# A change to a kernel

A Trainium2 kernel in Tile. Each change is traced through the code before it is run; then its result is given, and at the end why.

## The inputs

From the reference program:

~~~python
D_MODEL = 1024
BATCH = 1
SEQ = 256
DEPTH = 2
CHUNK = 64
Q_BLOCK = 128
EPS = 1e-6
MAX_OFFSET = 4096
HG_HEADS = 4
HG_DK = 128
HG_DV = 128
HG_WIDTH = HG_HEADS * HG_DV
MLA_HEADS = 8
MLA_NOPE = 64
MLA_ROPE = 32
MLA_V = 64
MLA_Q_LORA = 384
MLA_KV_LORA = 256
MLA_DQK = MLA_NOPE + MLA_ROPE
MLA_WIDTH = MLA_HEADS * MLA_V
ROPE_BASE = 10000.0
N_EXPERTS = 16
N_GROUPS = 4
EXPERTS_PER_GROUP = N_EXPERTS // N_GROUPS
TOPK_GROUPS = 1
TOP_K = 2
D_EXPERT = 512
IN_SIZES = (HG_HEADS * HG_DK,
            HG_HEADS * HG_DK,
            HG_HEADS * HG_DV,
            HG_WIDTH,
            MLA_Q_LORA,
            MLA_KV_LORA,
            MLA_ROPE,
            2 * D_MODEL)
IN_COLS = int(sum(IN_SIZES))
IN_SPLITS = tuple(int(v) for v in np.cumsum(IN_SIZES)[:-1])
GRID_W = 64
CTX_LEN = 256
N_MIXERS = 4
BLOCK = 128
WINDOW = 128
WIN_HEADS = 16
WIN_KV = 4
WIN_HD = 64
AX_HEADS = 8
AX_KV = 2
AX_HD = 128
ML_HEADS = 4
ML_DK = 128
ML_DV = 256
ML_CHUNK = 128
D_FF = 2816
def setup_inputs(seed=0):
    out = dict(first_inputs(seed))
    for name, value in second_inputs(seed + 1).items():
        if name != "x":
            out[name + "_2"] = value
    return out
def setup_inputs(seed=0):
    import zlib
    import numpy as np
    out = dict(_drawn_inputs(seed))
    spreads = {}
    factors = {'norm1_g': 3.889,
     'hg_lb_logits': 3.277,
     'hg_norm_g': 3.274,
     'q_norm_g': 3.676,
     'kv_norm_g': 5.863,
     'win_q_norm_2': 8.0,
     'win_k_norm_2': 8.0,
     'win_sink_2': 8.0}
    for name, (base, spread) in spreads.items():
        noise = np.random.default_rng([zlib.crc32(name.encode()), seed]).standard_normal(out[name].shape)
        drawn = base * np.exp(spread * noise) if base else spread * noise
        out[name] = jnp.asarray(drawn.astype(out[name].dtype))
    for name, factor in factors.items():
        out[name] = (out[name] * factor).astype(out[name].dtype)
    return out
~~~

## The kernel

This version passes the check below. Parts that the changes do not touch are left out, as marked.

~~~python
from contextlib import ExitStack, contextmanager, nullcontext
import numpy as np
import concourse.bass as bass
import concourse.tile as tile
from concourse import mybir
from concourse._compat import with_exitstack
F32 = mybir.dt.float32
F32R = mybir.dt.float32r
BF = mybir.dt.bfloat16
I32 = mybir.dt.int32
AF = mybir.ActivationFunctionType
OP = mybir.AluOpType
AX = mybir.AxisListType
PSUM = bass.MemoryType.PSUM
D = 1024
T = 256
KD = D // 128
EPS = 1e-6
NE = 16
SL = 64
# ... lines 21 to 43 left out
        at = sum(x.shape[1] for x in parts)
# ... lines 45 to 58 left out
        same = p[:, None] // m == p[None, :] // m
# ... lines 60 to 87 left out
def tile_kernel(ctx, tc, A, out, dbg=None, stop=None):
    nc = tc.nc
    uid = [0]
    def nm(p="t"):
        uid[0] += 1
        return f"{p}_{uid[0]}"
    def pool(name, bufs=1, space=None, es=ctx, side=None):
        kw = dict(name=name, bufs=bufs)
        if side:
            kw["side"] = side
        if space is not None:
            kw["space"] = space
        return es.enter_context(tc.tile_pool(reuse_waits="tile", **kw))
# ... lines 101 to 104 left out
    ring = pool("ring", bufs=6)
    def ctile(shape, dt=F32, name=None):
        n = name or nm("c")
        return const.tile(shape, dt, name=n, tag=n)
    V, S, G, PE = nc.vector, nc.scalar, nc.gpsimd, nc.tensor
# ... lines 110 to 121 left out
    def widen(es, n):
        ext = pool(nm("ringx"), n, es=es)
        rings.extend([ext] * n)
        es.callback(lambda: [rings.remove(ext) for _ in range(n)])
    def load_w(src, r0, kc, c0, n, q=None):
# ... lines 127 to 135 left out
    cst = ctile([128, _TABLES["tables"].shape[1]], name="cst")
# ... lines 137 to 140 left out
    xtok = [wtile(1, D)[:, 0] for _ in range(2)]
# ... lines 142 to 145 left out
    for i, rows in enumerate(_ROWS):
        n = sum(r for _, r in rows)
# ... lines 148 to 151 left out
    def stage_rows(i, st, queue):
        at = 0
        for name, r in _ROWS[i]:
            if ":" in name:
                base, off = name.split(":")
                flat = A[base].rearrange("l k (n p) -> (l k n) p", p=128)
                src = flat[int(off):int(off) + r]
            else:
                a = A[name]
                pat = {1: "(n p) -> n p", 2: "l (n p) -> (l n) p", 3: "l k (n p) -> (l k n) p"}[len(a.shape)]
                src = a.rearrange(pat, p=128)
            queue.dma_start(st[at:at + r], src)
            at += r
    tp_es = ExitStack()
    tp = pool("trig", 1, es=tp_es)
    first = [tp.tile([128, 128], F32, name=f"stage{i}") for i in range(2)]
    for i in range(2):
        stage_rows(i, first[i], nc.scalar)
    posi = tp.tile([128, T], I32, name="posi")
    nc.scalar.dma_start(posi, A["positions"][0:1, :].to_broadcast([128, T]))
# ... lines 172 to 180 left out
    def later_rows():
        nc.sync.dma_start(rbias, A["router_bias"][None, :].to_broadcast([128, NE]))
        nc.sync.dma_start(sink, A["win_sink_2"].to_broadcast([128, 16]))
# ... lines 184 to 187 left out
    ident = C("ident")
# ... lines 189 to 194 left out
    xT = ctile([128, KD, T], name="xT")
# ... lines 196 to 203 left out
    def sigmoid_(dst, x):
        S.activation(dst, x, AF.Exp, scale=-1.0)
        S.activation(dst, dst, AF.Ln, bias=1.0)
        S.activation(dst, dst, AF.Exp, scale=-1.0)
    flip = [0]
    def evac(dst, src):
        flip[0] ^= 1
        if flip[0]:
            V.tensor_copy(dst, src)
        else:
            S.copy(dst, src)
# ... lines 215 to 221 left out
    def put_cols(pp, i, st):
        n, c0 = stage[i]
        ps = pp.tile([128, 512], F32, name=nm("ps"), tag="ps")
        PE.transpose(ps[:, :n], st[:n], ident[:n, :n])
# ... lines 226 to 228 left out
    put_cols(par, 0, first[0])
# ... lines 230 to 233 left out
    for b, at, v in ((0, SLOTS - 1, 0), (1, SLOTS - 1, 1), (1, SLOTS + 15, 2)):
        V.tensor_copy(crep[b][:, :, at], cact[:, 8 * v:8 * v + 8])
    for t in range(2):
        for g in range(2):
            ps = par.tile([128, 512], F32, name=nm("ps"), tag="ps")
            for k in range(4):
                PE.transpose(ps[:, 128 * k:128 * k + 128], xtok[t][:, 512 * g + 128 * k:512 * g + 128 * k + 128], ident)
            evac(xT[:, 4 * g:4 * g + 4, 128 * t:128 * t + 128], ps.rearrange("p (k t) -> p k t", k=4))
    put_cols(par, 1, first[1])
# ... lines 243 to 252 left out
        V.tensor_scalar(n_, n_, 12582912.0, None, op0=OP.add)
        V.tensor_scalar(n_, n_, 12582912.0, None, op0=OP.subtract)
# ... lines 255 to 274 left out
    V.tensor_copy(identb, ident)
# ... lines 276 to 292 left out
    def ada_init(key):
        m = Obj()
        m.t = ctile([128, 2, 48], name=f"mod{key}")
        mods[key] = m
        return m
    def ada_group(key, js, P, sp):
# ... lines 299 to 304 left out
        ps = P.tile([128, 512], F32, name=nm("ps"), tag="ad")
# ... lines 306 to 311 left out
        S.copy(a, ps)
        p2 = P.tile([128, 4, 128], F32, name=nm("ps"), tag="ad")
        for b in range(4):
            PE.transpose(p2[:, b], a[:, 128 * b:128 * b + 128], ident)
# ... lines 316 to 321 left out
        done.update((key, j) for j in js)
    def mod(key, part, k, v=0):
        assert (key, 2 * part + k // 4) in done
        return mods[key].t[:, v, 8 * part + k:8 * part + k + 1]
    def gain(key, part, gname, goff, name, v=0, t=None, half=None):
# ... lines 327 to 330 left out
        ks = slice(4 * hs[0], 4 * hs[-1] + 4)
# ... lines 332 to 334 left out
    def rstd_of(sumps, n, dst):
        S.activation(dst, sumps, AF.Ln, scale=1.0 / n, bias=epsc[:dst.shape[0]])
        S.activation(dst, dst, AF.Exp, scale=-0.5)
# ... lines 338 to 343 left out
    class Stats:
        def __init__(self, pp, sq, at_once=False):
            self.ps = pp.tile([128, 512], F32, name=nm("ps"), tag="ps")
            self.sq, self.n, self.first = sq, 0, 0 if at_once else KD - 3
        def add(self, k):
# ... lines 349 to 351 left out
            after_square(S.activation(sq, xT[:, k], AF.Square))
            if 0 < n <= self.first:
                V.tensor_tensor(rnorm, rnorm, sq, OP.add)
            if n >= self.first:
                PE.matmul(self.ps[:, :T], ones, rnorm if n == self.first else sq, start=(n == self.first), stop=(n == KD - 1))
            if n == KD - 1:
                rstd_of(self.ps[:, :T], D, rnorm)
    def norm_stats(x, pp, sp, also):
        ps = pp.tile([128, 512], F32, name=nm("ps"), tag="ps")
# ... lines 361 to 365 left out
        r = sp.tile([128, T], F32, name=nm("rs"), tag="rs", bufs=1)
        rstd_of(ps[:, :T], D, r)
        return r
    def split_act(hi, lo, src, lo_eng=None):
        S.copy(hi, src)
        (lo_eng or V).tensor_tensor(lo, src, hi.bitcast(F32), OP.subtract)
    def norm_split(x, gn, sh, pp, sp, w, hh=None, hl=None, before=None, late=None, r=None):
# ... lines 373 to 381 left out
        if late is not None:
            r = norm_stats(x, pp, sp, lambda k: None)
# ... lines 384 to 393 left out
        if before is None:
            r = norm_stats(x, pp, sp, lambda k: V.tensor_scalar(w[k], x[:, k], gn[:, k:k + 1], None, op0=OP.mult))
        else:
            ps = pp.tile([128, 2, T], F32, name=nm("ps"), tag="ps")
# ... lines 398 to 404 left out
            r1 = sp.tile([128, T], F32, name=nm("r1"), tag="r1", bufs=1)
            r = sp.tile([128, T], F32, name=nm("rs"), tag="rs", bufs=1)
            rstd_of(ps[:, 0], D, r1)
            V.tensor_tensor(r, r1, r1, OP.mult)
            V.tensor_tensor(r, r, ps[:, 1], OP.mult)
            rstd_of(r, D, r)
# ... lines 411 to 421 left out
    def pair(hlp, shape):
        n = int(np.prod(shape))
        assert n <= 1024
        r = []
        for p in ("hi", "lo"):
            t = hlp.tile([128, 1024], F32R, name=nm(p), tag="hl")[:, :n]
            if len(shape) > 1:
                names = "abcd"[:len(shape)]
                t = t.rearrange("p (%s) -> p %s" % (" ".join(names), " ".join(names)), **dict(zip(names, shape)))
            r.append(t)
        return r
    def split_to(hi, lo, raw, lo_eng=None):
        S.copy(hi, raw)
        (lo_eng or V).tensor_tensor(lo, raw, hi.bitcast(F32), OP.subtract)
    def split_w(raw, hlp, kc, widths=(128, 128)):
        r, at = [], 0
# ... lines 438 to 446 left out
    def mm3(ps, wh, wl, ah, al, start, stop):
        PE.matmul(ps, wh, ah, start=start, stop=False, skip_group_check=True)
        PE.matmul(ps, wh, al, start=False, stop=False, skip_group_check=True)
        latest[0] = PE.matmul(ps, wl, ah, start=False, stop=stop, skip_group_check=True).ins
    def dense2(pp, ws, a, kc, k0=0, tag="mm"):
        ps = pp.tile([128, 2, T], F32, name=nm("mm"), tag=tag)
        for k in range(kc):
            for b, (wh, wl) in enumerate(ws):
                n = wh.shape[2]
                mm3(ps[:n, b], wh[:, k0 + k], wl[:, k0 + k], a[0](k), a[1](k), k == 0 and b == 0, k == kc - 1)
        return ps
    def dense_tok(pp, ws, hh, hl):
        ps = pp.tile([128, 2, 256], F32, name=nm("mm"), tag="mm")
        for k in range(KD):
            wh, wl = ws[k // 4]
            for t in range(2):
                ts = slice(128 * t, 128 * t + 128)
                mm3(ps[:, t], hh[:, k, ts], hl[:, k, ts], wh[:, k % 4], wl[:, k % 4], k == 0 and t == 0, k == KD - 1)
        return ps
    def weave(steps, fillers):
        fillers = list(fillers)
        for _ in steps:
# ... lines 469 to 472 left out
    def token_mix(l):
        key = (0, l)
        with ExitStack() as es:
            mix_es = ExitStack()
            sq_ = pool("tmq", 1, es=mix_es)
            half = pool("half", HALVES, es=es, side="right")
            hlp = pool("hl", 8, es=es, side="right")
            hp = pool("h", 1, es=es, side="right")
            sp_ = pool("tms", 1, es=es, side="right")
            mixing = ("z", "mk", "at", "st3", "t2", "kpe", "rq", "tb")
            bufs = {"t1": 6, "z": 6, "t2": 4, "ad": 1, "mk": 1, "at": 2, "st3": 2, "kpe": 1, "rq": 1, "tb": 1, "sm": 4}
            class SP:
                def tile(self, shape, dt, name=None, tag=None, bufs=None, bufs_=bufs):
                    tag = {"sq": "t1", "rs": "t1", "adas": "ad", "s2": "t2", "p": "t2", "pT": "t2", "adar": "sm"}.get(tag, tag)
                    return (sq_ if tag in mixing else sp_).tile(shape, dt, name=name, tag=tag, bufs=bufs_[tag])
            sp = SP()
            pp = pool("tmp", 1, PSUM, es)
            def H(shape=(128, 2, T), dt=F32):
                return half.tile(list(shape), dt, name=nm("half"), tag="half")
            class PP:
                def tile(self, shape, dt, name=None, tag=None):
                    return pp.tile(shape, dt, name=name, tag=tag, bufs={"ps": 1, "ad": 1, "mm": 3, "lv": 2, "o": 1}[tag])
            P = PP()
            cst1 = sq_.tile([128, _TABLES["tables1"].shape[1]], F32, name="cst1")
# ... lines 497 to 501 left out
            def bc2(x):
                return x[:, None, :].to_broadcast([x.shape[0], 2, T])
# ... lines 504 to 506 left out
            hl = hp.tile([128, KD, T], F32R, name="hl")
# ... lines 508 to 519 left out
            if l == 0:
                late = [H((128, 3, 128)) for _ in range(2)]
# ... lines 522 to 525 left out
            wt = [H() for _ in range(4)]
            norm_split(xT, None if l == 0 else gn1(), lambda k: mod(key, 0, k), P, sp, [wt[k // 2][:, k % 2] for k in range(KD)], hh, hl,
# ... lines 528 to 532 left out
            R = [Obj() for _ in range(2)]
# ... lines 534 to 556 left out
            def query(s):
# ... lines 558 to 570 left out
                V.tensor_tensor(kd.rearrange("p h (c t) -> p (h c) t", t=64), bl,
                                bl[:, :, 63:64].to_broadcast([128, 8, 64]), OP.subtract)
# ... lines 573 to 575 left out
            def value(s):
# ... lines 577 to 584 left out
                S.copy(r.vt, ps)
# ... lines 586 to 596 left out
            def states(s):
                r = R[s]
                ps = P.tile([128, 2, 2, 128], F32, name=nm("ps"), tag="ps")
                for t in range(2):
                    for i in range(2):
                        PE.transpose(ps[:, t, i], r.kd[:, i, 128 * t:128 * t + 128], ident)
# ... lines 603 to 606 left out
                at_ = [P.tile([128, 4, 128], F32, name=nm("lv"), tag="lv") for _ in range(2)]
                for i in range(2):
                    for c in range(3):
                        rw = slice(64 * (c % 2), 64 * (c % 2) + 64)
                        PE.matmul(at_[c % 2][:, 2 * (c // 2) + i], kdt[rw, c // 2, i], r.vt[rw, c // 2, 128 * i:128 * i + 128],
                                  start=(i == 0 and c < 2), stop=(i == 1), skip_group_check=True)
                S.copy(r.st[:, :, 0], at_[0][:, 0:2])
# ... lines 614 to 617 left out
            def decays(s):
                r = R[s]
                r.Z = []
                for m in (2, 4, 8, 16, 32, 64):
# ... lines 622 to 624 left out
                    V.tensor_tensor(zb, bb, bb[:, :, mh - 1:mh].to_broadcast([128, n, m]), OP.subtract)
# ... lines 626 to 631 left out
            def recur(s):
                r = R[s]
                po = P.tile([128, 2, T], F32, name=nm("o"), tag="o")
                for i in range(2):
                    for t in range(2):
                        ts = slice(128 * t, 128 * t + 128)
                        mk = sp.tile([128, 7, 128], F32, name=nm("mk"), tag="mk")
                        for j0, j1 in ((0, 4), (4, 7)):
                            ps = P.tile([128, 4, 128], F32, name=nm("lv"), tag="lv")
                            for j in range(j0, j1):
                                a_, b_ = (r.Z[j][:, i, ts], r.Z[j][:, i, ts]) if j < 6 else (r.kk[:, i, ts], r.q[:, i, ts])
                                PE.matmul(ps[:, j - j0], a_, b_, start=(j == j0), stop=(j == j1 - 1), skip_group_check=True)
                            V.tensor_tensor(mk[:, j0:j1], ps[:, :j1 - j0], lv[:, j0:j1], OP.mult)
                        at = sp.tile([128, 128], F32, name=nm("at"), tag="at")
                        V.tensor_reduce(at, mk.rearrange("p l t -> p t l"), axis=AX.X, op=OP.add)
                        o = po[:, i]
                        PE.matmul(o[:, ts], r.vt[:, t, 128 * i:128 * i + 128], at, start=(t == 0 and i == 0), stop=False, skip_group_check=True)
                        for c in (2 * t, 2 * t + 1):
                            if c:
                                cs = slice(64 * c, 64 * c + 64)
# ... lines 652 to 656 left out
                pn = P.tile([128, 2, T], F32, name=nm("ps"), tag="ps")
# ... lines 658 to 697 left out
                pq = P.tile([128, 2, T], F32, name=nm("ps"), tag="ps")
# ... lines 699 to 721 left out
            def keys_values():
                raw = load_w(A["w_kv_up"][l], 0, 2, 0, 1024)
                rv = raw.rearrange("p k (h d) -> p k h d", h=8)
                for s in range(2):
# ... lines 726 to 731 left out
                    for b in range(2):
                        kx = M.kx[2 * s + b] = H()
                        for r in (64, 96):
                            S.copy(kx[r:r + 32], M.kpe[r:r + 32, None, :].to_broadcast([32, 2, T]))
                        V.tensor_tensor(kx[0:64], ps[64 * b:64 * b + 64], bc2(M.rq[64 * b:64 * b + 64, 1]), OP.mult)
                pr = P.tile([128, 2, 128], F32, name=nm("ps"), tag="ps")
                for t in range(2):
                    PE.transpose(pr[:, t], M.rq[:, 1, 128 * t:128 * t + 128], ident)
# ... lines 740 to 745 left out
                for t in range(2):
                    ts = slice(128 * t, 128 * t + 128)
                    ps = P.tile([128, 512], F32, name=nm("mm"), tag="mm")
                    for k in range(2):
                        mm3(ps, ka[0](k)[:, ts], ka[1](k)[:, ts], hi[:, k], lo[:, k], k == 0, k == 1)
# ... lines 751 to 755 left out
            tiles = ((0, slice(0, 128)), (1, slice(128, 384)))
            def attend():
                for hb in range(4):
# ... lines 759 to 779 left out
                    for e in range(2):
                        hd = 2 * hb + e
                        pt = P.tile([128, 512], F32, name=nm("ps"), tag="ps")
                        for j in range(3):
                            PE.transpose(pt[:, 128 * j:128 * j + 128], pts[e][:, 128 * j:128 * j + 128], ident)
# ... lines 785 to 848 left out
            ssq = P.tile([128, 512], F32, name=nm("ps"), tag="ps")
            def squares(k):
                sq = sp.tile([128, T], F32, name=nm("sq"), tag="sq") if k else rnorm
                after_square(S.activation(sq, xT[:, k], AF.Square))
# ... lines 853 to 858 left out
                if k == KD - 1:
                    rstd_of(ssq[:, 0:2], D, rtok)
# ... lines 861 to 864 left out
            tp1 = P.tile([128, 512], F32, name=nm("ps"), tag="lv")
            PE.transpose(tp1[0:16, 0:128], g16.rearrange("p a b -> p (a b)"), ident)
            g_row = sp.tile([128, 128], F32, name=nm("grow"), tag="t1")
            V.tensor_copy(g_row[0:16], tp1[0:16, 0:128])
            tp2 = P.tile([128, 512], F32, name=nm("ps"), tag="lv")
            for q in range(4):
                PE.transpose(tp2[0:32, 16 * q:16 * q + 16], g_row[0:16].rearrange("r (c q) -> r q c", q=4)[:, q], ident[0:16, 0:16])
# ... lines 872 to 875 left out
            V.tensor_tensor(wrg, wrt, experts.gn[:, :, None].to_broadcast([128, KD, NE]), OP.mult)
            for k in range(KD):
                PE.matmul(lg[:, 64:64 + NE], mod(key, 3, k).to_broadcast([128, 128]), wrt[:, k], start=(k == 0), stop=(k == KD - 1), skip_group_check=True)
            S.copy(logit0, lg[:, 64:64 + NE])
            for n in range(4):
                ps = dense2(P, split_w(load_w(A["w_out"][l], 0, 8, 256 * n, 256), hlp, 8), mga, 8)
                for e in range(2):
                    k = 2 * n + e
                    V.scalar_tensor_tensor(xT[:, k], ps[:, e], mod(key, 2, k), xT[:, k], op0=OP.mult, op1=OP.add)
                    squares(k)
                    for t in range(2):
                        PE.matmul(lg[:, NE * t:NE * t + NE], xT[:, k, 128 * t:128 * t + 128], wrg[:, k], start=False, stop=(k == KD - 1), skip_group_check=True)
                ada(f"o{n}")
            S.copy(lgs, lg[:, 0:2 * NE].rearrange("p (t e) -> p t e", t=2))
        dump(f"x_tm{l}", xT)
        return experts
    class Experts:
        def __init__(self, l):
            self.l, self.es, self.n = l, ExitStack(), 0
# ... lines 895 to 900 left out
            self.ext = pool(nm("ringx"), 4, es=self.es)
# ... lines 902 to 905 left out
        def turns(self, es):
            widen(es, 6)
            rings.extend([self.ext] * 4)
            es.callback(lambda: [rings.remove(self.ext) for _ in range(4)])
        def spare(self):
            n = len(rings)
            for p in range(len(self.order) - 6, len(self.order)):
                if rings[p % n] is ring:
                    last = [x % n for x in range(len(self.order) - 6, len(self.order))]
                    i = next(i for i in range(n) if i not in last and rings[i] is not ring)
# ... lines 916 to 930 left out
    def moe(l, experts):
        key = (0, l)
        with ExitStack() as es:
            es.enter_context(experts.es)
            wts = experts.wts
            experts.turns(es)
            mp = pool("moe", 1, es=es)
            sp = pool("moes", 2, es=es)
            pp = pool("moep", 1, PSUM, es)
            def ps_(tag="gu", shape=(128, 512)):
                return pp.tile(list(shape), F32, name=nm("ps"), tag=tag, bufs={"gu": 2, "t": 1, "y": 1, "yT": 1}[tag])
            class PP:
                def tile(self, shape, dt, name=None, tag=None):
                    return ps_("gu")
            P = PP()
            xps = ps_("yT", (128, KD, T)).rearrange("p (t a) b -> p t (a b)", t=2)
            for k in range(KD):
                for t in range(2):
                    PE.transpose(xps[:, t, 128 * k:128 * k + 128], xT[:, k, 128 * t:128 * t + 128], ident)
# ... lines 950 to 955 left out
            V.tensor_tensor(bi, sc_, rbias[:, None, :].to_broadcast([128, 2, NE]), OP.add)
            be = sp.tile([128, 4, SL], F32, name=nm("be"), tag="heo", bufs=1).rearrange("p a b -> p (a b)")[:, 0:128].rearrange("p (n i j) -> p n i j", i=4, j=4)
# ... lines 958 to 963 left out
            def ahead(m, v):
                n = m.shape[1]
                V.tensor_tensor(m, v[:, :, :, None].to_broadcast([128, n, 4, 4]), v[:, :, None, :].to_broadcast([128, n, 4, 4]), OP.is_ge)
            def ahead_low(m, v):
                n = m.shape[1]
                for i in range(1, 4):
                    V.tensor_tensor(m[:, :, i, 0:i], v[:, :, i:i + 1].to_broadcast([128, n, i]), v[:, :, 0:i], OP.is_gt)
# ... lines 971 to 985 left out
            V.tensor_tensor(mkb.rearrange("p t (g e) -> p (t g) e", e=4), wins, ws[:, 5][:, :, None].to_broadcast([128, 8, 4]), OP.mult)
# ... lines 987 to 998 left out
            V.tensor_tensor(cmb, cmb, mx[:, 1][:, :, None].to_broadcast([128, 2, NE]), OP.mult)
            dump(f"cmb{l}", cmb)
            ht = [mp.tile([128, 2, D], F32R, name=f"ht{i}") for i in range(2)]
            slots = C("slots")
            def rows(g):
                for t in range(2):
                    sl = slice(512 * g, 512 * g + 512)
# ... lines 1006 to 1011 left out
            def gained(dst, ps, k0, n):
                for i in range(n):
                    k = k0 + i
                    if k % 2:
                        S.activation(dst[:, k], ps[:, i], AF.Identity, scale=gainp[:, 0, k:k + 1], bias=gainp[:, 1, k:k + 1])
                    else:
                        V.tensor_scalar(dst[:, k], ps[:, i], gainp[:, 0, k:k + 1], gainp[:, 1, k:k + 1], op0=OP.mult, op1=OP.add)
            def gather(dst, cols_, ks):
                for k0 in ks:
# ... lines 1021 to 1026 left out
                    gained(dst, ps.rearrange("p (k n) -> p k n", n=T), k0, 2)
            def scatter_tab(pg, e, pt, w, n=2):
                pw = sp.tile([128, 2, n, 128 // n], F32, name=nm("pw"), tag="pw", bufs=1)
                ps = ps_("t")
                for t in range(2):
                    V.tensor_scalar(pw[:, t], pg(t).bitcast(F32)[:, None, :].to_broadcast([128, n, 128 // n]), cmb[:, t, e:e + 1], None, op0=OP.mult)
                    PE.transpose(ps[:, 128 * t:128 * t + 128], pw[:, t].rearrange("p a b -> p (a b)"), ident)
                j = sp.tile([128, T], BF, name=nm("jk"), tag="jk", bufs=1)
# ... lines 1035 to 1049 left out
            def swiglu(ps, tag):
                n = ps.shape[1]
                x_ = sp.tile([128, 512], F32, name=nm("gx"), tag=tag, bufs=1)[64:128, 0:n]
# ... lines 1053 to 1055 left out
            def turn(x_, he):
                pt = ps_("t")
                for j in range(4):
                    PE.transpose(pt[:, SL * j:SL * j + SL], x_[:, 256 * (j // 2):256 * (j // 2) + 256].rearrange("p (c k) -> p k c", k=2)[:, j % 2],
                                 ident[64:128, 64:128])
                V.tensor_copy(he, pt[:, :4 * SL].rearrange("p (j s) -> p j s", j=4))
            def turn_few(x_, he, pad=False):
# ... lines 1063 to 1065 left out
                for j in range(2):
                    PE.transpose(pt[:, SL * j:SL * j + SL], x_.rearrange("p (c k) -> p k c", k=2)[:, j], ident[64:128, 64:128])
                V.tensor_copy(he[:, :, 0:SL // 2].rearrange("p (c j) s -> p j c s", c=2),
                              pt[:, :2 * SL].rearrange("p (j c s) -> p j c s", j=2, c=2))
            def cut(e, j, h):
                wd = wts[e, 1]
                return wd[h][:, j] if e == NE - 1 else wd[j // 2][:, j % 2, 512 * h:512 * h + 512]
# ... lines 1073 to 1080 left out
            def down(he, e, w, y, tag):
# ... lines 1082 to 1096 left out
            def run(steps):
                for _ in steps:
                    pass
            def scatter(y, pt):
                for i in range(2):
                    for k in range(4):
                        for h in range(2):
                            r = slice(64 * h, 64 * h + 64)
                            PE.matmul(yT[:, 4 * h + k], y[i][r, 128 * k:128 * k + 128], pt[r], start=False, stop=False, skip_group_check=True)
            def scatter_few(y, pt):
                for i in range(2):
                    for k in range(2):
                        for q in range(4):
                            r = slice(32 * q, 32 * q + 32)
                            PE.matmul(yT[:, 2 * q + k], y[i][r, 128 * k:128 * k + 128], pt[r], start=False, stop=False, skip_group_check=True)
            def beyond(e, w, level):
                at = SL if level == 1 else SL * level - SL // 2
                last = at + SL >= T
                if not last:
                    tc.mark_branch_hint_location(f"over{l}_{e}_{level}", "LikelyTaken", [mybir.EngineType.PE])
                po = sp.tile([128, 2], F32, name=nm("po"), tag="po", bufs=1)
                pg = sp.tile([128, 2, 2 * SL], F32R, name=nm("pg"), tag="pgo", bufs=1)
# ... lines 1119 to 1122 left out
                xr = sp.tile([128, 512], F32, name=nm("xr"), tag="gxo", bufs=1)
                for h in range(2):
# ... lines 1125 to 1129 left out
                    (S.copy if h else V.tensor_copy)(xr[64 * h:64 * h + 64], ps[64 * h:64 * h + 64])
                yield
                ps = ps_("t")
                for j in range(4):
                    PE.transpose(ps[:, 128 * j:128 * j + 128], xr[:, 128 * j:128 * j + 128], ident)
                xo = sp.tile([128, KD, SL], F32, name=nm("xo"), tag="xo", bufs=1)
# ... lines 1136 to 1138 left out
                ptl = sp.tile([128, T], F32R, name=nm("pto"), tag="pto", bufs=1)
                wc = sp.tile([128, 2], F32, name=nm("wc"), tag="wc", bufs=1)
# ... lines 1141 to 1147 left out
                he = sp.tile([128, 4, SL], F32, name=nm("heo"), tag="heo", bufs=1)
                (turn_few if level == 1 else turn)(x_, he)
                y = [sp.tile([128, 256], F32R, name=nm("yo"), tag=f"yo{i}", bufs=1) for i in range(2)] if level == 1 else y_
                for m in (down_few if level == 1 else down)(he, e, wc[:, 1:2], y, "gu"):
                    pass
                (scatter_few if level == 1 else scatter)(y, ptl)
                if not last:
                    with tc.If(counts[e % 4] > (at + SL // 2 if level == 1 else at + SL), label=f"over{l}_{e}_{level}"):
# ... lines 1156 to 1164 left out
            def places(g):
                lists[g] = mp.tile([128, 2, 4 * SL], F32R, name=nm("PG"), tag="PG", bufs=1)
                for t in range(2):
                    placed[0] = V.tensor_tensor(lists[g][:, t].rearrange("p (e s) -> p e s", s=SL), slots[:, None, :].to_broadcast([128, 4, SL]),
                                    pos[:, t, 4 * g:4 * g + 4, None].to_broadcast([128, 4, SL]), OP.is_equal).ins
            def features(g, ks):
                if g not in xgs:
                    xgs[g] = mp.tile([128, KD, 4 * SL], F32, name=nm("xg"), tag="b8", bufs=2)
# ... lines 1173 to 1178 left out
            for e in range(NE):
                g, j = divmod(e, 4)
                if j == 0:
                    _, counts = nc.values_load_multi_w_load_instructions(cnt[0:1, e:e + 4], min_val=0, max_val=T)
# ... lines 1183 to 1190 left out
                tc.mark_branch_hint_location(f"over{l}_{e}", "LikelyTaken", [mybir.EngineType.PE])
# ... lines 1192 to 1194 left out
                if e == 0:
                    yT = ps_("yT", (128, KD, T))
                    with tc.issue_after(m.ins):
                        for i in range(4):
                            zero = chunkb[64:128]
                            PE.matmul(yT[:, 2 * i:2 * i + 2].rearrange("p a (b c) -> p (a b) c", c=128), zero, zero[:, None, :].to_broadcast([64, 4, 128]),
                                      start=True, stop=False, skip_group_check=True)
                x_ = swiglu(ps, "gx")
                tabs[e] = (mp.tile([128, T], F32R, name=nm("PT"), tag="PT", bufs=3), sp.tile([128, 1], F32, name=nm("w2"), tag="w2", bufs=3))
                scatter_tab(lambda t: lists[g][:, t, SL * j:SL * j + SL], e, *tabs[e])
                he[e] = mp.tile([128, 4, SL], F32, name=nm("he"), tag="he", bufs=2)
# ... lines 1206 to 1209 left out
                with tc.If(counts[j] > SL, label=f"over{l}_{e}") as longer:
                    more = beyond(e, w, 1)
                    place(e - 2)
                    second((0,))
                    next(more)
                    second((1,))
                    next(more)
                    turn(x_, he[e])
                    second((2,))
                    next(more)
                    second((3,))
                    run(more)
# ... lines 1222 to 1232 left out
            if l == 0:
                nsq = [0]
                def sq():
                    nsq[0] ^= 1
                    return sp.tile([128, 512], F32, name=nm("sq"), tag="gxo" if nsq[0] else "gx", bufs=1)[:, 0:T]
                st = Stats(P, sq, True)
            pt, w = tabs[NE - 1]
            if l:
                mark = sp.tile([128, 1], F32, name=nm("mark"), tag="wp")
                with tc.issue_after(S.copy(mark, he[NE - 1][:, 0, 0:1]).ins):
                    exp_ln_tables()
                for t in range(2):
                    x2 = sp.tile([128, D], BF, name=nm("x2"), tag="gxo" if t else "gx", bufs=1)
                    rs = sp.tile([128, 2], F32, name=nm("rs"), tag="wc" if t else "po", bufs=1)
                    S.activation(x2, win_raw[t], AF.Square, accum_out=rs[:, 0:1])
                    rstd_of(rs[:, 0:1], D, rs[:, 1:2])
                    V.tensor_scalar(win_raw[t], win_raw[t], rs[:, 1:2], None, op0=OP.mult)
            for h in range(2):
                fs = slice(256 * h, 256 * h + 256)
# ... lines 1252 to 1258 left out
                for i in range(2):
                    for k in range(2):
                        for q in range(2):
                            r = slice(64 * q, 64 * q + 64)
                            m = PE.matmul(yT[:, 4 * h + 2 * q + k], y_[i][r, fs][:, 128 * k:128 * k + 128], pt[r], start=False, stop=False,
                                          skip_group_check=True)
                for k in range(4 * h, 4 * h + 4):
                    V.scalar_tensor_tensor(xT[:, k], yT[:, k], mod(key, 5, k), xT[:, k], op0=OP.mult, op1=OP.add)
# ... lines 1267 to 1273 left out
        dump(f"x_moe{l}", xT)
    win_loads = [lambda t=t: load_w(A["ctx_2"][0], 128 * t, 1, 0, D)[:, 0] for t in range(2)]
    win_loads += [lambda c=c: load_w(A["win_w_qkv_2"][0], 0, 8, c, 256) for c in (1024, 1280)]
    win_raw = []
    def win_attention(l, key):
        with ExitStack() as es:
            hlp = hlp2[0]
            wp = pool("wbig", 1, es=es)
            cst2 = wp.tile([128, _TABLES["tables2"].shape[1]], F32, name="cst2")
# ... lines 1283 to 1288 left out
            sp = pool("wsm", 2, es=es)
            pp = pool("wps", 1, PSUM, es)
            class PP:
                def tile(self, shape, dt, name=None, tag=None):
                    tag = {"ad": "ps"}.get(tag, tag)
                    return pp.tile(shape, dt, name=name, tag=tag, bufs={"ps": 3, "mm": 4, "o": 1}[tag])
            P = PP()
            hh, hl, ch, cl = (wide(t) for t in ("hh", "hl", "ch", "cl"))
            kh, kl = [wp.tile([128, 4, 2, T], F32R, name=n) for n in ("kh", "kl")]
            class Blocks:
                def __init__(self, tag):
                    self.t = [sp.tile([128, 2, T], F32, name=nm(tag), tag=tag, bufs=4) for _ in range(4)]
# ... lines 1301 to 1306 left out
            for k in range(0, KD, 2):
                ps = P.tile([128, 2, T], F32, name=nm("ps"), tag="ps")
                for i in range(2):
                    for t in range(2):
                        turned = PE.transpose(ps[:, i, 128 * t:128 * t + 128], cx[t][:, 128 * (k + i):128 * (k + i) + 128], ident)
                w_ = sp.tile([128, 2, T], F32, name=nm("cw"), tag="pTw", bufs=4)
                for i in range(2):
                    if k % 4 < CE:
                        V.tensor_scalar(w_[:, i], ps[:, i], gc[:, k + i:k + i + 1], mod(key, 0, k + i, 1), op0=OP.mult, op1=OP.add)
                    else:
                        S.activation(w_[:, i], ps[:, i], AF.Identity, scale=gc[:, k + i:k + i + 1], bias=mod(key, 0, k + i, 1))
                split_act(ch[:, k:k + 2], cl[:, k:k + 2], w_)
            h, hc = act(hh, hl), act(ch, cl)
# ... lines 1320 to 1322 left out
            wv = [pair(hlp, (4, 256)) for _ in range(2)]
# ... lines 1324 to 1327 left out
            p2 = P.tile([128, 2, T], F32, name=nm("ps"), tag="ps")
            for k in range(KD):
                sq = sp.tile([128, 2, T], F32, name=nm("sq"), tag="hs" if k % 2 else "xk")
                S.activation(sq[:, 0], xT[:, k], AF.Square)
                S.activation(sq[:, 1], xT[:, k], AF.Square, scale=fg[:, k:k + 1])
# ... lines 1333 to 1337 left out
                with tc.issue_after(turned.ins):
                    PE.matmul(p2.rearrange("p a b -> p (a b)"), ones, sq.rearrange("p a b -> p (a b)"), start=(k == PAIR), stop=(k == KD - 1))
            r1 = cosp
            rstd_of(p2[:, 0], D, r1)
            V.tensor_tensor(rnorm, r1, r1, OP.mult)
            V.tensor_tensor(rnorm, rnorm, p2[:, 1], OP.mult)
            rstd_of(rnorm, D, rnorm)
# ... lines 1345 to 1348 left out
            norm_split(xT, gn, lambda k: mod(key, 0, k), P, sp, [wx[:, k] for k in range(KD)], hh, hl, r=rnorm)
            for k in range(KD):
                V.scalar_tensor_tensor(xT[:, k], xT[:, k], col("final_g", k), cosp, op0=OP.mult, op1=OP.mult)
            dump("x_first", xT)
            cosw, sinw = C("cosw"), C("sinw")
            def bc2(x):
                return x[:, None, :].to_broadcast([128, 2, T])
# ... lines 1356 to 1365 left out
                    p2 = P.tile([128, 2, T], F32, name=nm("ps"), tag="ps")
                    PE.matmul(flat(p2), C("swap"), flat(x), start=True, stop=True)
                pn = P.tile([128, 2, T], F32, name=nm("ps"), tag="ps")
# ... lines 1369 to 1377 left out
            qs = [x.rearrange("p (a b) t -> p a b t", b=2) for x in (ch, cl)]
            def keys(c, a):
# ... lines 1380 to 1383 left out
                for p in range(2):
                    ph = slice(64 * p, 64 * p + 64)
                    for d in (p, 1 - p):
                        S.copy(kh[64 * d:64 * d + 64, p:4:2, c], x_[ph])
# ... lines 1388 to 1390 left out
            def queries(i, w):
# ... lines 1392 to 1396 left out
                for p in range(2):
                    ph, pl = slice(64 * p, 64 * p + 64), slice(64 - 64 * p, 128 - 64 * p)
                    hi = qs[g][ph, 2 * s:2 * s + 2, p]
                    S.copy(hi, x_[ph])
# ... lines 1401 to 1406 left out
            evac(vt[:, 2:4], dense_tok(P, wv, ch, cl))
# ... lines 1408 to 1419 left out
            def step(u):
# ... lines 1421 to 1423 left out
                ts = slice(128 * t, 128 * t + 128)
                sc = [P.tile([128, 512], F32, name=nm("mm"), tag="mm") for _ in range(2)]
                sm = sp.tile([128, 16], F32, name=nm("smw"), tag="smw", bufs=4)
                for e in range(2):
                    qe = qs[hb // 4][:, hb % 4, e, ts]
# ... lines 1429 to 1434 left out
                p_ = [sp.tile([128, 512], F32, name=nm("pw"), tag="pw", bufs=4) for _ in range(2)]
# ... lines 1436 to 1442 left out
                for e in range(2):
# ... lines 1444 to 1447 left out
                    pt = P.tile([128, 4, 128], F32, name=nm("ps"), tag="ps")
                    for j in range(4):
                        PE.transpose(pt[:, j], p_[e][:, 128 * j:128 * j + 128], ident)
                    pT.append(sp.tile([128, 4, 128], F32, name=nm("pTw"), tag="pTw", bufs=4))
                    if e:
                        S.copy(pT[e], pt)
# ... lines 1454 to 1460 left out
                split_act(out[0](hb)[:, ts], out[1](hb)[:, ts], po[:, 0:128])
# ... lines 1462 to 1477 left out
        dump(f"x_mix{l}", xT)
    split_ahead = []
    def split_first(raws):
        for raw in raws:
            split_ahead.append(split_w(raw, hlp2[0], 8))
    def wide(tag):
        return wide2[0].tile([128, KD, T], F32R, name=nm(tag), tag=tag)
    wide2, hlp2 = [], []
    def ffn_first(l):
        for j in range(2):
            yield load_w(A["ffn_w_up_2"][l], 0, 8, FF * j, 256)
    def conv_first():
        for j in (1, 2):
            yield load_w(A["sc_w_in_2"][0], 0, 8, 1024 * j, 256)
    def residual_dense(w_src, a, key, P, hlp, sq, then):
        a = a if callable(a[0]) else act(*a)
        st = Stats(P, sq)
        for g in range(2):
            for s in range(2):
                ws = split_w(load_w(w_src, 0, 8, 512 * g + 256 * s, 256), hlp, 8)
                if g and s:
                    then()
                ps = dense2(P, ws, a, 8)
                for e in range(2):
                    n = 4 * g + 2 * s + e
                    V.scalar_tensor_tensor(xT[:, n], ps[:, e], mod(key, 2, n), xT[:, n], op0=OP.mult, op1=OP.add)
                    st.add(n)
    def conv3(dst, y, w):
        S.activation(dst, y, AF.Copy, scale=w(1))
        V.scalar_tensor_tensor(dst[:, 1:T], y[:, 0:T - 1], w(0), dst[:, 1:T], op0=OP.mult, op1=OP.add)
        V.scalar_tensor_tensor(dst[:, 0:T - 1], y[:, 1:T], w(2), dst[:, 0:T - 1], op0=OP.mult, op1=OP.add)
    def short_conv(l, key):
        with ExitStack() as es:
            hlp = hlp2[0]
            sp = pool("ssm", 2, es=es)
            pp = pool("sps", 1, PSUM, es)
            class PP:
                def tile(self, shape, dt, name=None, tag=None):
                    tag = {"ad": "ps"}.get(tag, tag)
                    return pp.tile(shape, dt, name=name, tag=tag, bufs={"ps": 2, "mm": 6}[tag])
            P = PP()
            hh, hl, zh, zl = (wide(t) for t in ("hh", "hl", "ch", "cl"))
            gn = gain(key, 1, "norm_mix_2", 8 * l, f"gm_{l}")
            wt = [sp.tile([128, 2, T], F32, name=nm("wt"), tag=t) for t in ("y", "y", "d", "d")]
            norm_split(xT, gn, lambda k: mod(key, 0, k), P, sp, [wt[k // 2][:, k % 2] for k in range(KD)], hh, hl, r=rnorm)
            ada_fill("sc.n", P, sp)
            w_in = A["sc_w_in_2"][0]
            for g in range(2):
                for s in range(2):
                    n = 4 * g + 2 * s
                    pc, pu, pb = [dense2(P, split_ahead.pop(0) if split_ahead else split_w(load_w(w_in, 0, 8, 1024 * j + 128 * n, 256), hlp, 8),
                                         act(hh, hl), 8) for j in (1, 2, 0)]
                    y = sp.tile([128, 2, T], F32, name=nm("y"), tag="y")
                    S.copy(y, pc)
                    V.tensor_tensor(y, y, pu, OP.mult)
                    d = sp.tile([128, 2, T], F32, name=nm("d"), tag="d")
                    for e in range(2):
                        conv3(d[:, e], y[:, e], lambda tap: col("sc_conv_2", 8 * tap + n + e))
                    V.tensor_tensor(d, d, pb, OP.mult)
                    split_act(zh[:, n:n + 2], zl[:, n:n + 2], d)
            residual_dense(A["sc_w_out_2"][0], (zh, zl), key, P, hlp, lambda: sp.tile([128, 2, T], F32, name=nm("sq"), tag="y")[:, 0],
                           lambda: split_first(ffn_first(l)))
# ... lines 1540 to 1548 stand in the diff
                    return turns[-1].tile(*a, **kw)
            hlp = HL()
            sp = pool("fsm", 2, es=es)
            pp = pool("fps", 1, PSUM, es)
# ... lines 1553 to 1577 stand in the diff
                for s in range(n4 // 2):
                    c0 = 128 * g0 + 256 * s
                    rgu = [load_w(w_up, 0, 8, FF * j + c0, 256) for j in range(2)] if c0 else [None] * 2
                    rd = load_w(w_dn, c0, 2, 0, 1024)
                    cv = []
                    for j, r in enumerate(rgu):
                        ps = dense2(P, split_w(r, hlp, 8) if c0 else split_ahead.pop(0), act(hh, hl), 8)
                        y = sp.tile([128, 2, T], F32, name=nm("y"), tag="y")
                        S.copy(y, ps)
                        d = sp.tile([128, 2, T], F32, name=nm("d"), tag=f"d{j}")
                        for e in range(2):
                            conv3(d[:, e], y[:, e], lambda tap: conv_col(l, tap, j * nb + g0 + 2 * s + e))
                        cv.append(d)
                        if j == 0:
                            V.tensor_scalar(d, d, CLAMP, None, op0=OP.max)
                            sg = sp.tile([128, 2, T], F32, name=nm("sg"), tag="sgf")
                            sigmoid_(sg, d)
                            V.tensor_tensor(d, d, sg, OP.mult)
                    V.tensor_tensor(cv[0], cv[0], cv[1], OP.mult)
                    zh = sp.tile([128, 2, T], F32R, name=nm("zh"), tag="zh")
                    zl = sp.tile([128, 2, T], F32R, name=nm("zl"), tag="zl")
                    split_act(zh, zl, cv[0])
                    wd = []
                    for k in range(2):
                        wd.append(pair(hlp, (1024,)))
# ... lines 1603 to 1618 stand in the diff
    def ada_fill(site, P, sp):
        n = PLAN.get(site, 0)
        while n and todo:
            key, j = todo.pop(0)
            m = 1
            while m < min(n, SLOTS) and todo and todo[0][0] == key:
                todo.pop(0)
                m += 1
            ada_group(key, range(j, j + m), P, sp)
            n -= m
    def finish():
        with ExitStack() as es:
            fp = pool("fin", 1, es=es)
            pp = pool("finp", 2, PSUM, es)
            o = fp.tile([128, 2, D], F32, name="o")
            for t in range(2):
                for g in range(2):
                    ps = pp.tile([128, 512], F32, name=nm("ps"), tag="ps")
                    for k in range(4):
                        PE.transpose(ps[:, 128 * k:128 * k + 128], xT[:, 4 * g + k, 128 * t:128 * t + 128], ident)
                    evac(o[:, t, 512 * g:512 * g + 512], ps)
                nc.sync.dma_start(out[0, 128 * t:128 * t + 128], o[:, t])
    for b_ in range(2):
        for l in range(2):
            ada_init((b_, l))
            todo.extend(((b_, l), j) for j in range(12))
    for l in range(2):
        experts = token_mix(l)
        moe(l, experts)
        if stop == f"moe{l}":
            return finish()
    wide2.append(pool("wide", 1))
    hlp2.append(pool("hl2", 12))
    for l in range(2):
        key = (1, l)
        (win_attention if l == 0 else short_conv)(l, key)
        if stop == f"mix{l}":
            return finish()
# ... lines 1657 to 1663 stand in the diff
        "ffn_conv_2", "ffn_w_down_2", "win_w_qkv_2", "win_q_norm_2", "win_k_norm_2", "win_sink_2", "win_w_o_2",
        "sc_w_in_2", "sc_conv_2", "sc_w_out_2"]
def kernel(**inputs):
    import concourse.bacc as _bacc
    from concourse.bass_utils import run_bass_kernel_spmd as _run
    nc = _bacc.Bacc("TRN2", target_bir_lowering=False, num_devices=1)
    arrays, aps = {}, {}
    for name in _INS + list(_TABLES):
        a = _TABLES[name] if name in _TABLES else np.ascontiguousarray(inputs[name])
        arrays[f"in_{name}_dram"] = a
        aps[name] = nc.dram_tensor(f"in_{name}_dram", a.shape, mybir.dt.from_np(a.dtype), kind="ExternalInput").ap()
    o = nc.dram_tensor("out_0_dram", (1, T, D), F32, kind="ExternalOutput").ap()
    with tile.TileContext(nc) as tc:
        tile_kernel(tc, aps, o)
    r = _run(nc, [arrays], core_ids=[0])
    return r.results[0]["out_0_dram"]
~~~

## The check

Each version is built for the chip and then run in the instruction-level simulator with its race detector on. The run must end, and the outputs must be finite and agree with the reference within bounds. A version can fail by a data race, a semaphore race, a deadlock, NaN or inf, wrong values, a read of memory that it has not written, or a refusal by the build. The simulator fills memory that was never written with NaN and refuses most reads of bytes that still belong to an earlier tile. Tile gives a tile its slot at its first write; tiles of one tag take their slots in the order in which the code first writes them, while other ready work may be reordered; a deadlock over slots is found when the kernel is built. The race detector takes semaphore waits and drains, with what follows from them, as order. Queue order serves between TensorE's matmuls and transposes, except in the row-tile case below; on another engine it does not order a compute instruction's write after an earlier compute instruction's read, whatever the distance. It also counts as data races, when nothing orders them, two engines on one PSUM bank and 32-partition quadrant, reads included; two matmuls from different row tiles of one tiling mode into one bank and quadrant; and two Pool instructions in which different Q7 cores both read or both write the same 16 partitions, the cores being counted from each operand's start partition. A wait on an engine's compute instruction covers its earlier compute instructions. Most reads of SBUF or PSUM bytes last written under another tensor's name are refused, padding included.

## Change 1, to the kernel above

~~~diff
--- before.py
+++ after.py
@@ -1540,9 +1540,10 @@
         dump(f"x_mix{l}", xT)
     def conv_ffn(l, key):
         with ExitStack() as es:
-            widen(es, 2)
-            more = pool("fhl", 3, es=es)
-            turns = [hlp2[0]] * 12 + [more] * 3
+            widen(es, 1 if l else 2)
+            n_more = 2 if l else 3
+            more = pool("fhl", n_more, es=es)
+            turns = [hlp2[0]] * 12 + [more] * n_more
             class HL:
                 def tile(self, *a, **kw):
                     turns.append(turns.pop(0))
@@ -1553,25 +1554,45 @@
             class PP:
                 def tile(self, shape, dt, name=None, tag=None):
                     tag = {"ad": "ps"}.get(tag, tag)
-                    return pp.tile(shape, dt, name=name, tag=tag, bufs={"ps": 1, "mm": 3, "yT": 1}[tag])
+                    return pp.tile(shape, dt, name=name, tag=tag, bufs={"ps": 1, "mm": 3, "yT": 4}[tag])
             P = PP()
             hh, hl = wide("hh"), wide("hl")
+            if l:
+                lp = pool("fl", 1, es=es)
+                xt = lp.tile([128, 2, D], F32, name="xt")
+                row = lp.tile([128, D], F32, name="row")
             gn = gain(key, 4, "norm_ffn_2", 8 * l, f"gf_{l}")
             wt = [sp.tile([128, 2, T], F32, name=nm("wt"), tag=t) for t in ("d0", "d0", "d1", "d1")]
             norm_split(xT, gn, lambda k: mod(key, 3, k), P, sp, [wt[k // 2][:, k % 2] for k in range(KD)], hh, hl, r=rnorm)
             ada_fill(f"ffn{l}.n", P, sp)
             w_up, w_dn = A["ffn_w_up_2"][l], A["ffn_w_down_2"][l]
-            yT = pp.tile([128, KD, T], F32, name=nm("yT"), tag="yT")
+            yq = [pp.tile([128, 512], F32, name=nm("yT"), tag="yT") for _ in range(4)]
+            yT = [yq[n // 2][:, T * (n % 2):T * (n % 2) + T] for n in range(KD)]
             first = [True] * 4
             nb = FF // 128
             def down(g, zh, zl, wd):
                 for k in range(2):
                     wdh, wdl = wd[k]
                     last = g + k == nb - 1
-                    for n in range(KD):
+                    for n in range(0 if l else KD):
                         ns = slice(128 * n, 128 * n + 128)
-                        mm3(yT[:, n], wdh[:, ns], wdl[:, ns], zh[:, k], zl[:, k], first[n // 2], last)
+                        mm3(yT[n], wdh[:, ns], wdl[:, ns], zh[:, k], zl[:, k], first[n // 2], last)
                         first[n // 2] = False
+            def down_tok(g, zh, zl, wd):
+                for t in range(2):
+                    ts = slice(128 * t, 128 * t + 128)
+                    for n in range(2):
+                        ns = slice(512 * n, 512 * n + 512)
+                        for k in range(2):
+                            wdh, wdl = wd[k]
+                            mm3(yq[2 * t + n], zh[:, k, ts], zl[:, k, ts], wdh[:, ns], wdl[:, ns], g + k == 0, g + k == nb - 1)
+            def turned(src, dst):
+                ps = P.tile([128, 512], F32, name=nm("ps"), tag="ps")
+                for k in range(4):
+                    PE.transpose(ps[:, 128 * k:128 * k + 128], src(k), ident)
+                S.copy(dst, ps)
+            if l:
+                down = down_tok
             pend = None
             for g0 in range(0, nb, 4):
                 n4 = min(4, nb - g0)
@@ -1603,16 +1624,29 @@
                         split_to(*wd[-1], rd[:, k])
                     if pend:
                         down(*pend)
+                    if l and 8 <= g0 + 2 * s < 12:
+                        t = (g0 + 2 * s - 8) // 2
+                        for g in range(2):
+                            turned(lambda k: xT[:, 4 * g + k, 128 * t:128 * t + 128], xt[:, t, 512 * g:512 * g + 512])
+                        turned(lambda k: mod(key, 5, 4 * t + k).to_broadcast([128, 128]), row[:, 512 * t:512 * t + 512])
                     pend = (g0 + 2 * s, zh, zl, wd)
                 ada_fill(f"ffn{l}.g{g0 // 4}", P, sp)
             if l == 0:
                 split_first(conv_first())
                 st = Stats(P, lambda: sp.tile([128, 2, T], F32, name=nm("sq"), tag="sgf")[:, 0], True)
             down(*pend)
-            for n in range(KD):
-                V.scalar_tensor_tensor(xT[:, n], yT[:, n], mod(key, 5, n), xT[:, n], op0=OP.mult, op1=OP.add)
+            for n in range(0 if l else KD):
+                V.scalar_tensor_tensor(xT[:, n], yT[n], mod(key, 5, n), xT[:, n], op0=OP.mult, op1=OP.add)
                 if l == 0:
                     st.add(n)
+            if l:
+                for t in range(2):
+                    for n in range(2):
+                        ns = slice(512 * n, 512 * n + 512)
+                        o = sp.tile([128, 512], F32, name=nm("o"), tag=("sgf", "y")[n])
+                        V.tensor_tensor(o, yq[2 * t + n], row[:, ns], OP.mult)
+                        V.tensor_tensor(o, o, xt[:, t, ns], OP.add)
+                        nc.sync.dma_start(out[0, 128 * t:128 * t + 128, ns], o)
         dump(f"x_ffn{l}", xT)
     todo = []
     done = set()
@@ -1657,7 +1691,6 @@
         conv_ffn(l, key)
         if stop == f"ffn{l}":
             return finish()
-    finish()
 _INS = ["x", "c", "positions", "ada_w", "ada_b", "norm1_g", "w_in", "hg_lb_logits", "hg_norm_g", "q_norm_g", "w_q_up",
         "kv_norm_g", "w_kv_up", "w_br_a", "w_br_b", "w_out", "norm2_g", "w_router", "router_bias", "w_gate", "w_up",
         "w_down", "final_g", "c_2", "ctx_2", "c_ctx_2", "ada_w_2", "ada_b_2", "norm_mix_2", "norm_ffn_2", "ffn_w_up_2",
~~~

### Trace

1. The hunks in order.
 - `widen(es, 1 if l else 2)`, `n_more = 2 if l else 3`: at l=1 one ring extension fewer, and 14 "hl" turns instead of 15.
 - PP: tag "yT" becomes `bufs=4`.
 - New pool "fl" at l=1: `xt` [128,2,1024] and `row` [128,1024], F32.
 - `yT` becomes four [128,512] tiles `yq`, with eight views `yT[n]`.
 - `down` loops over nothing at l=1; `down_tok` replaces it, and `turned` transposes four blocks through "ps".
 - In steps 8 and 10, `xt` and `row` are filled.
 - The tail at l=1 multiplies, adds and stores straight to `out`; the final `finish()` is removed.

2. PSUM. "ps" 1 and "mm" 3 take one bank each: `dense2` tiles are [128,2,256] F32, 2 KiB. The old yT was 8·256·4 = 8 KiB, four banks in one slot. Now there are four slots of 512·4 = 2 KiB. The total is 1+3+4 = 8 banks both ways, so it fits. All four `yq` stay live to the end and each has its own slot.

3. SBUF. `xt` adds 2·1024·4 = 8192 bytes and `row` 4096, 12288 in all. Freed at l=1: one "hl" tile, [128,1024] F32R, 4096 bytes. The ring slot's size is set in `wtile`/`load_w`, whose bodies are left out; the loads here are 8×256 or 2×1024 floats, 8192 bytes. That sums to 12288 freed against 12288 added. The `o` tiles are 2 KiB in tags "sgf" and "y", whose tiles are [128,2,256] F32, also 2 KiB. No growth appears.

4. Layer 0. `yT[n] = yq[n // 2][:, T*(n%2):...]`. For n=0 `first[0]` is True and the bank opens; n=1 uses columns 256..511 with `first[0]` False, whose cleared bits make the first write overwrite. n=7 lies in `yq[3]`, columns 256..511. These are the old bank positions. `V.scalar_tensor_tensor(xT[:, n], yT[n], ...)` still runs for eight n. Unchanged in effect.

5. Layer 1, `down_tok`. `mm3(yq[2*t+n], zh[:,k,ts], zl[:,k,ts], wdh[:,ns], wdl[:,ns], ...)`. Stationary is zh [128 ff, 128 tokens], moving is [128 ff, 512 features], output [128 tokens, 512 features] F32, exactly one bank. Both operands are F32R. Products are zh·wdh, zh·wdl, zl·wdh: the same three terms as before (hi·hi, hi·lo, lo·hi). Legal and right.

6. Do the flags open and close each bank once? nb = 2816/128 = 22. Pended g runs 0, 2, ..., 20.
 - g=0, k=0: start True on the first of the three matmuls, for each (t,n).
 - k=1: 0+1≠0, so it accumulates. Middle, g=10: neither flag.
 - g=20, k=1: 21 == nb−1, stop.
The Trainium skill's PSUM page says a first_mm matmul clears bits over the whole bank in the quadrants written; here each group fills its own bank alone, so no other group is harmed.

7. Can 14 "hl" slots deadlock? A step allocates 4 tiles for the gate split, 4 for the up split and 4 for `wd`, and `down(*pend)`, reading the preceding step's `wd`, is traced afterwards. From the previous wd's first tile c'0, the current wd tiles are numbers 12, 13, 14, 15. Tile p+14 is in the same pool as p, since `turns` has length 14, with 12 or 2 tiles between. So at worst wd[1]'s hi waits for c'0 and its lo for c'1, that is for the k=0 matmuls of `down(*pend)`. Those read the previous `zh`, `zl`, `wd` and write `yq`; none needs the current wd[1]. They are ready work and may be scheduled ahead of the blocked split. The old 15 could make the last tile wait similarly, on one tile.

8. Closer at the start: step 0 pops eight tiles from `split_ahead`, held in hlp2's 12. Its wd takes four more hlp2 slots: full at 12. Step 1's gate and up splits wait for dense reads of step 0, which need nothing later. Then wd[0] takes the two `more` slots, and wd[1] needs two hlp2 slots: the gate and up tiles free after their dense, or c'0 and c'1 after `down(*pend)`. Neither wait is circular. At the last step only the trailing `down(*pend)` remains. No cycle.

9. Ring with seven turns at l=1: a step loads two rgu and one rd, and all are consumed by splits of the same step. Three held at once fit, and the callback removes exactly the n entries added. The rotation inside `load_w` is left out.

10. Which steps fill `xt` and `row`? `8 <= g0+2*s < 12`: g0=8 gives s=0 → 8, t=0, and s=1 → 10, t=1. For t=0 the two g calls fill xt[:,0,0:512] and [512:1024], and row[:,0:512] comes from mod k=0..3; t=1 fills the rest. All 12 KiB are written before the tail. The lambdas run inside the call, so g and t are current.

11. Is the broadcast transpose right? Input [p,j] = mod[p], so the output is [j,p] = mod[p]: every token partition holds feature 128·(4t+k)+p. `mod(key,3,k).to_broadcast([128,128])` already serves as an F32 stationary operand in `token_mix`, and step 0 is legal there; a transpose is the same matmul with the identity per the TensorE page. The six `turned` calls share the single "ps" bank, each released by its `S.copy`. v=0 matches the old `mod(key,5,n)`.

12. Has the modulation been computed by step 8? `mod` asserts `(key, 10)` and `(key, 11)` in `done`. Formerly needed only after every `ada_fill(f"ffn1.g..")`; now after only sites through ffn1.g1. PLAN is left out, so whether the assertion holds cannot be read off; this is the residual risk.

13. Does xT hold the right value then? `residual_dense` in `short_conv` finished all xT[:, n], and nothing in `conv_ffn` writes xT at l=1 now that the old loop is empty. `xt` is therefore the residual the old code added at the end.

14. Tail. `V.tensor_tensor(o, yq[...], row, mult)` has one PSUM input, legal for VectorE; the add has two SBUF inputs, all starting at partition 0, one quadrant. Four `o` tiles: two in "sgf" and two in "y", each tag with 2 slots, so t=0 and t=1 differ. The earlier sg and y tiles are released by their readers, and `o` is wholly written before it is read. VectorE reads one yq bank while TensorE may write another: different banks.

15. Output: `out[0, 128t:128t+128, ns]` over t and n covers 256×1024 once. `finish()` formerly transposed xT with no further norm, so the result is equal. At the end `dump` would show an old xT, but the call passes `dbg=None`.

16. Weighing. No fault is found in banks, flags, slots or values. The riskiest new access is the read of mod part 5 at steps 8 and 10, guarded by the assert and depending on an unseen PLAN; the slot wait closes with `down(*pend)` not needing the new wd. The SBUF sum balances. The forecast is a pass.

Verdict before the run: it passes the check (chance of passing: 84 in 100).

### Result

The version deadlocked.

~~~text
DeadlockException: Deadlock detected!
Tile yT_4193_26341 (needed by I-26644, InstMatmult from kernel.py::448) is waiting for a slot of tag 'yT' of pool 'fps' (bufs=1); all of that tag's slots are held by yT_4192_26340.
Tile w_4300_27172 (needed by I-27173, InstDMACopy from kernel.py::128) is waiting for a slot of tag 'w' of pool 'ringx_4176' (bufs=2); all of that tag's slots are held by w_4245_26728, w_4267_26929.
Tile lo_4266_26878 (needed by I-26880, InstTensorTensor from kernel.py::435) is waiting for a slot of tag 'hl' of pool 'fhl' (bufs=3); all of that tag's slots are held by hi_4230_26630, hi_4232_26634, lo_4231_26631.
Tile hi_4280_27011 (needed by I-27013, InstTensorCopy from kernel.py::434) is waiting for a slot of tag 'hl' of pool 'hl2' (bufs=12); all of that tag's slots are held by hi_4206_26473, hi_4208_26477, hi_4263_26873, hi_4265_26877, hi_4272_26939, hi_4278_27007, lo_4207_26474, lo_4209_26478, lo_4233_26635, lo_4264_26874, lo_4273_26940, lo_4279_27008.
Tile zh_4261_26869 (needed by I-26871, InstTensorCopy from kernel.py::370) is waiting for a slot of tag 'zh' of pool 'fsm' (bufs=2); all of that tag's slots are held by zh_4204_26469, zh_4228_26626.
Tile w_4348_27582 (needed by I-27583, InstDMACopy from kernel.py::128) is waiting for a slot of tag 'w' of pool 'ring' (bufs=6); all of that tag's slots are held by w_4268_26931, w_4269_26933, w_4302_27176, w_4324_27377, w_4325_27379, w_4326_27381.
If the tiles on a line above must be live at the same time, raise bufs= for their tag or give some of them another tag.
  line 1709, in kernel: with tile.TileContext(nc) as tc:
~~~

## Trying a fix

The first line names tag 'yT' of pool 'fps' with bufs=1: yT_4193 waits while yT_4192 holds the only slot. Ringx with bufs=2 and fhl with bufs=3 place it at l=0. The change writes "yT": 4 into the dictionary in `PP.tile`, but `yq` is made by `pp.tile(...)`, which bypasses that class. `pool("fps", 1, PSUM, es)` therefore supplies one slot. The old single yT fitted it. Now `yq[0]` lives until the tail after the last `down`, while the first `down` must write `yq[1]`; the tail waits for later matmuls, whose `zh` tiles wait for slots held until that write has run. The other lines, on w, hl and zh, follow from the stopped matmuls. The list comprehension set it off. A repair has to give four slots to four live tiles; calling `P.tile` makes the intended count effective.

~~~diff
--- before.py
+++ after.py
@@ -1567,5 +1567,5 @@
             ada_fill(f"ffn{l}.n", P, sp)
             w_up, w_dn = A["ffn_w_up_2"][l], A["ffn_w_down_2"][l]
-            yq = [pp.tile([128, 512], F32, name=nm("yT"), tag="yT") for _ in range(4)]
+            yq = [P.tile([128, 512], F32, name=nm("yT"), tag="yT") for _ in range(4)]
             yT = [yq[n // 2][:, T * (n % 2):T * (n % 2) + T] for n in range(KD)]
             first = [True] * 4
~~~

`P.tile` passes bufs=4, so each `yq` tile has a slot and the first `down` can write all four. PSUM then holds 1 + 3 + 4 = 8 banks, exactly full. The deadlock arose on leaving the TileContext, after the code was traced, so the asserts on mod part 5 held. The hidden risk is layer 1: 14 "hl" turns, the smaller ring and the SBUF sum. The waits there end with the pending `down`, which outweighs that risk. Chance of passing: 88 in 100.

The patched version passed the check.

The passing run confirms that four "yT" slots end the deadlock in layer 0, and that layer 1, with 14 "hl" turns and the smaller ring, builds and gives values within bounds. It does not prove any hunk alone, and the patched version was not run on a chip. The patch cures the fault, gives up no part of the change, and no other printed allocation needs mending.

## Why change 1 failed

The rule comes from the message and the Tile rules: tiles of one tag share its `bufs` slots, and that number is the one which reaches the pool, by the call or by the pool's default. Before the change the same direct call on the pool was harmless, because one `yT` tile covered all four banks and needed only one slot.

On a chip. The build stops while the instructions are being ordered, so no program exists and nothing reaches a chip.

The trace in hindsight. Step 2 went wrong: "Now there are four slots of 512·4 = 2 KiB" and "each has its own slot". It took the number in `PP.tile` to govern `yq` without checking which object the call goes through. As written, the sum was 1 + 3 + 1 banks, with four live tiles on one slot.

Step 4 then called layer 0 "Unchanged in effect". It checked banks and flags, but the passage from n=1 to n=2 crosses from `yq[0]` to `yq[1]`, where the wait arises. Steps 7 and 8 traced "hl" slots on the premise that the matmuls of `down(*pend)` can run; in the failing version they could not, and in the patched version they can. Step 16's "No fault is found in banks, flags, slots or values" falls with step 2.

Step 12's doubt about `mod` was already answered by the failing run: the exception comes at `with tile.TileContext(nc) as tc:`, after the body was traced, so the assert had held.

To carry over. When a change splits one long-lived tile into several of the same tag, follow the allocating call to the pool object it uses and read the `bufs` that reaches it, from the call or from the pool's default; a count edited in a wrapper does nothing for calls that bypass the wrapper.
